# A change to a kernel

A Trainium2 kernel in Tile. Each change is traced through the code before it is run; then its result is given, and at the end why.

## The inputs

From the reference program:

~~~python
D_MODEL = 1024
BATCH = 1
SEQ = 1024
DEPTH = 1
GRID_W = 64
CTX_LEN = 256
N_MIXERS = 2
N_MOD = 6
NORM_EPS = 1e-6
NA_HEADS = 16
NA_HEAD_DIM = D_MODEL // NA_HEADS
NA_WIN_H = 8
NA_WIN_W = 16
HY_FILTER_WIDTH = 64
HY_EMB_DIM = 33
HY_BANDS = (HY_EMB_DIM - 1) // 2
HY_SHORT_WIDTH = 3
HY_DECAY_TARGET = 1e-2
HY_SHORT_DECAY_PCT = 0.3
HY_LONG_DECAY_PCT = 1.5
D_FF = 2816
FFN_CONV_WIDTH = 3
kernel_name = 'hybrid_na_hyena_diffusion_block'
~~~

The reference program's inputs, by name, type and shape:

~~~text
x: float32 [1, 1024, 1024]
c: float32 [1, 1024]
ctx: float32 [1, 256, 1024]
c_ctx: float32 [1024]
l0_w_mod: float32 [1024, 6144]
l0_b_mod: float32 [6144]
l0_norm1: float32 [1024]
l0_norm2: float32 [1024]
l0_na_w_qkv: float32 [1024, 3072]
l0_na_q_gain: float32 [64]
l0_na_k_gain: float32 [64]
l0_na_rpb: float32 [16, 15, 31]
l0_na_w_o: float32 [1024, 1024]
l0_ffn_w_up: float32 [1024, 5632]
l0_ffn_conv_w: float32 [3, 2816]
l0_ffn_conv_b: float32 [2816]
l0_ffn_w_down: float32 [2816, 1024]
l1_w_mod: float32 [1024, 6144]
l1_b_mod: float32 [6144]
l1_norm1: float32 [1024]
l1_norm2: float32 [1024]
l1_hy_w_in: float32 [1024, 3072]
l1_hy_b_in: float32 [3072]
l1_hy_short_w: float32 [3, 3072]
l1_hy_short_b: float32 [3072]
l1_hy_f_w1: float32 [33, 64]
l1_hy_f_b1: float32 [64]
l1_hy_f_w2: float32 [64, 64]
l1_hy_f_b2: float32 [64]
l1_hy_f_w3: float32 [64, 64]
l1_hy_f_b3: float32 [64]
l1_hy_f_wout: float32 [64, 2048]
l1_hy_f_freq: float32 [64]
l1_hy_d_bias: float32 [1024]
l1_hy_w_out: float32 [1024, 1024]
l1_hy_b_out: float32 [1024]
l1_ffn_w_up: float32 [1024, 5632]
l1_ffn_conv_w: float32 [3, 2816]
l1_ffn_conv_b: float32 [2816]
l1_ffn_w_down: float32 [2816, 1024]
~~~

## The kernel

This version passes the check below. Parts that the changes do not touch are left out, as marked.

~~~python
from contextlib import ExitStack
import numpy as np
import concourse.bass as bass
import concourse.tile as tile
from concourse import mybir
from concourse.masks import make_identity
from concourse._compat import with_exitstack
F32 = mybir.dt.float32
F32R = mybir.dt.float32r
AF = mybir.ActivationFunctionType
ALU = mybir.AluOpType
AX = mybir.AxisListType
PSUM = bass.MemoryType.PSUM
DRAM = bass.MemoryType.DRAM
P = 128
D = 1024
KC = D // P
SEQ = 1024
CTX = 256
ROWS, COLS = 16, 64
NB = 8
WH, WW = 8, 16
HEADS = 16
DH = 64
NPAIR = HEADS // 2
DFF = 2816
NF = DFF // P
EPS = 1e-6
SCALE = DH ** -0.5
NT = NB + CTX // P
TORD = [NB, NB + 1] + list(range(NB))
BIG = 1e30
HALF = 512
MW = 256
AHEAD = 1
# ... lines 36 to 41 stand in the diff
    nc = tc.nc
    PE, ACT, DVE, POOL, SP = nc.tensor, nc.scalar, nc.vector, nc.gpsimd, nc.sync
    def pool(name, bufs=1, space=None, side=None):
        kw = {}
        if space is not None:
            kw["space"] = space
        if side is not None:
            kw["side"] = side
        if space is not DRAM:
            kw["reuse_waits"] = "tile"
        return tc.tile_pool(name=name, bufs=bufs, **kw)
    def f(ap):
        return ap.bitcast(F32)
    xv = x.rearrange("(r b j) d -> b r j d", r=ROWS, b=NB, j=8)
    ov = out.rearrange("(r b j) d -> b r j d", r=ROWS, b=NB, j=8)
    const = ctx.enter_context(pool("const"))
    dram = ctx.enter_context(pool("dram", space=DRAM))
    ident = const.tile([P, P], F32, name="ident")
    make_identity(nc, ident)
    ones = const.tile([P, 1], F32, name="ones")
    POOL.memset(ones, 1.0)
    mhalf = const.tile([P, 4], F32, name="mhalf")
    POOL.memset(mhalf, -0.5)
    cc_sb = const.tile([P, KC, 2], F32, name="cc_sb")
    SP.dma_start(out=cc_sb, in_=cc)
    cs = const.tile([P, KC, 2], F32, name="cs")
    ACT.activation(cs, cc_sb, AF.Exp, scale=-1.0)
    DVE.tensor_scalar(cs, cs, 1.0, None, ALU.add)
    DVE.reciprocal(cs, cs)
    DVE.tensor_tensor(cs, cs, cc_sb, ALU.mult)
    c4 = const.tile([P, KC, 2, 2], F32R, name="c4")
    DVE.tensor_copy(c4[:, :, 0, :], cs)
    DVE.tensor_tensor(c4[:, :, 1, :], cs, f(c4[:, :, 0, :]), ALU.subtract)
    s1 = const.tile([P, KC, 2], F32, name="s1")
    b1 = const.tile([P, KC, 2], F32, name="b1")
    s2 = const.tile([P, KC], F32, name="s2")
# ... lines 78 to 88 stand in the diff
        htl[t] = slot(order[2 * i + 1], f"htl{t}", shape=(P, KC, P))
    wm = w_mod.rearrange("(k p) n -> p k n", p=P)
    wpool = ExitStack()
    wsb = wpool.enter_context(pool("wsb", side="right"))
    pstack = ctx.enter_context(ExitStack())
    ps = pstack.enter_context(pool("ps", space=PSUM))
    wq = {}
    wraw = {}
    def fetch_w(p, k):
        wraw[p, k] = wsb.tile([P, 3 * P], F32, tag="w", bufs=WB, name=f"wraw{p}_{k}")
        SP.dma_start(out=wraw[p, k], in_=w_qkv[p, k])
    def prep_w(p, k, raw=None):
        if raw is None:
            raw = wraw.pop((p, k))
        wh = wsb.tile([P, 3 * P], F32R, tag="w", bufs=WB, name=f"wh{p}_{k}")
        wl = wsb.tile([P, 3 * P], F32R, tag="w", bufs=WB, name=f"wl{p}_{k}")
        ACT.activation(wh, raw, AF.Copy)
        POOL.tensor_tensor(wl, raw, f(wh), ALU.subtract)
        wq[p, k] = (wh, wl)
    def norm_rows(t, sq, ss):
        ACT.activation(sq, t, AF.Square, accum_out=ss)
        DVE.tensor_scalar(ss, ss, 1.0 / D, EPS, ALU.mult, ALU.add)
        POOL.tensor_tensor(ss, ss, mhalf[:, 0:1], ALU.pow)
    att = ExitStack()
    sa = att.enter_context(pool("sa"))
    xin = {}
    def load_x(t):
        xt = sa.tile([P, D], F32, tag="pt", bufs=4, name=f"xt{t}")
        if t < NB:
            SP.dma_start(out=xt, in_=xv[t])
        else:
            SP.dma_start(out=xt, in_=ctxt[(t - NB) * P:(t - NB + 1) * P, :])
        xin[t] = xt
    def stats_x(t):
        ss = const.tile([P, 1], F32, tag="ss", bufs=3, name=f"ss{t}")
        norm_rows(xin[t], htl[t].rearrange("p a b -> p (a b)"), ss)
        DVE.tensor_scalar(xin[t], xin[t], ss, None, ALU.mult)
    def transpose_x(t):
        for g in range(2):
            pt = ps.tile([P, 4, P], F32, tag="tr", bufs=3, name=f"pt{t}_{g}")
            for k in range(4):
                PE.transpose(pt[:, k, :], xin[t][:, (4 * g + k) * P:(4 * g + k + 1) * P], ident)
            v = sa.tile([P, 4, P], F32, tag="p", bufs=4, name=f"hv{t}_{g}")
            j = 0 if t < NB else 1
            for k in range(4):
                kk = 4 * g + k
                sc, sh = s1[:, kk, j:j + 1], b1[:, kk, j:j + 1]
                if g == 0:
                    DVE.tensor_scalar(v[:, k, :], pt[:, k, :], sc, sh, ALU.mult, ALU.add)
                else:
                    ACT.activation(v[:, k, :], pt[:, k, :], AF.Identity, bias=sh, scale=sc)
            hh = hth[t][:, 4 * g:4 * g + 4, :]
            ACT.activation(hh, v, AF.Copy)
            (DVE if g == 0 else POOL).tensor_tensor(htl[t][:, 4 * g:4 * g + 4, :], v, f(hh), ALU.subtract)
    with pool("sm") as sm:
        segs = [1024, 1536, 0, 512]
        MB = 6
        mraw = {}
        def load_m(i):
            si, k2 = divmod(i, 4)
            mraw[i] = sm.tile([P, 2, HALF], F32, tag="mraw", bufs=MB, name=f"mraw{i}")
            SP.dma_start(out=mraw[i], in_=wm[:, 2 * k2:2 * k2 + 2, segs[si]:segs[si] + HALF])
        def load_w(i):
            raw = sm.tile([P, 2, 3 * P], F32, tag="wr0", bufs=4, name=f"wr0_{i}")
            SP.dma_start(out=raw, in_=w_qkv[0, 2 * i:2 * i + 2].rearrange("k p n -> p k n"))
            for k in range(2):
                prep_w(0, 2 * i + k, raw[:, k, :])
# ... lines 156 to 158 left out
        SP.dma_start(out=comb_sb, in_=comb)
        bcol = const.tile([P, 48], F32, name="bcol")
        SP.dma_start(out=bcol, in_=b_col)
        n1c = const.tile([P, KC], F32, name="n1c")
        SP.dma_start(out=n1c, in_=n1)
        n2c = const.tile([P, KC], F32, name="n2c")
        SP.dma_start(out=n2c, in_=n2)
        gain_sb = const.tile([P, 2], F32, name="gain_sb")
        SP.dma_start(out=gain_sb, in_=gains)
        cw = const.tile([P, NF, 3], F32, name="cw")
        SP.dma_start(out=cw, in_=conv_w)
        cb = const.tile([P, NF], F32, name="cb")
        SP.dma_start(out=cb, in_=conv_b)
        qg = const.tile([P, 1], F32, name="qg")
        DVE.tensor_scalar(qg, gain_sb[:, 0:1], -SCALE, None, ALU.mult)
# ... lines 174 to 176 left out
        pc = ps.tile([P, 2, KC, 2], F32, tag="po", bufs=1, name="pc")
        for si in range(4):
            pm = ps.tile([4, HALF], F32, tag="pq", bufs=2, name=f"pm{si}")
            for k2 in range(4):
                i = 4 * si + k2
                mh = sm.tile([P, 2, HALF], F32R, tag="mh", bufs=2, name=f"mh{i}")
                ml = sm.tile([P, 2, HALF], F32R, tag="ml", bufs=2, name=f"ml{i}")
                ACT.activation(mh, mraw[i], AF.Copy)
                DVE.tensor_tensor(ml, mraw[i], f(mh), ALU.subtract)
# ... lines 186 to 193 left out
                for k in range(2):
                    kk = 2 * k2 + k
                    lw = c4[:, kk, :, :].rearrange("p a b -> p (a b)")
                    PE.matmul(pm, lw, mh[:, k, :], start=(kk == 0), stop=False)
                    PE.matmul(pm, lw, ml[:, k, :], start=False, stop=(kk == KC - 1))
                if i in (13, 14):
                    stats_x(TORD[i - 13])
            row = sm.tile([4, HALF], F32, tag="mrow", bufs=1, name=f"mrow{si}")
            ACT.activation(row, pm, AF.Copy)
            for k in range(4):
                PE.matmul(pc[:, si // 2, 4 * (si % 2) + k, :], row[:, k * P:(k + 1) * P], comb_sb, start=True,
                          stop=True)
            if si == 1:
                DVE.tensor_tensor(s1, pc[:, 0], bcol[:, 8:16].unsqueeze(2).broadcast_to([P, KC, 2]), ALU.add)
                DVE.scalar_tensor_tensor(s1, s1, 1.0, n1c.unsqueeze(2).broadcast_to([P, KC, 2]), ALU.add, ALU.mult)
            if si == 3:
                DVE.tensor_tensor(b1, pc[:, 1], bcol[:, 0:8].unsqueeze(2).broadcast_to([P, KC, 2]), ALU.add)
        load_w(2)
        load_w(3)
    sb = att.enter_context(pool("att"))
    mi = sb.tile([P, 3 * P], F32, name="mi")
    SP.dma_start(out=mi, in_=mask_i)
    mr = sb.tile([P, ROWS], F32, name="mr")
    SP.dma_start(out=mr, in_=mask_r)
    bias = sb.tile([P, 5, 2 * P], F32, name="bias")
    POOL.memset(bias[:, 0, :], 0.0)
    pth, ptl = [], []
    def make_pt():
        for i in range(2):
            for l in (pth, ptl):
                l.append(sa.tile([P, 6, 2, P], F32R, tag="pt", bufs=4, name=f"pt{i}_{len(ptl)}"))
                POOL.memset(f(l[i][:, 0, 1, :]), 0.0)
                POOL.memset(f(l[i][:, 3, 0, :]), 0.0)
# ... lines 227 to 229 left out
    def qkv_gen(p):
        late = []
        for t in TORD:
            c0 = 0 if t < NB else P
            pq = ps.tile([P, 3 * P], F32, tag="pq", bufs=2, name=f"pq{p}_{t}")
            for k in range(KC):
                wh, wl = wq[p, k]
                PE.matmul(pq[:, c0:], hth[t][:, k, :], wh[:, c0:], start=(k == 0), stop=False)
                yield 1
                PE.matmul(pq[:, c0:], hth[t][:, k, :], wl[:, c0:], start=False, stop=False)
                yield 1
                PE.matmul(pq[:, c0:], htl[t][:, k, :], wh[:, c0:], start=False, stop=(k == KC - 1))
                if p + 1 == NPAIR and k == 0 and t in (2, 3, 4, 5):
                    wo_prep(t - 2)
# ... lines 244 to 246 left out
                if t == TORD[-1] and p + 1 < NPAIR:
                    prep_w(p + 1, k)
                    if k + WB - 16 < KC:
                        fetch_w(p + 1, k + WB - 16)
                yield 1
                if k == 3 and late:
                    for x in k_stack(p, late.pop()):
                        yield x
            n = (2 * P - c0) // DH
            sq = sb.tile([P, 4, DH], F32, tag="qsq", bufs=1, name=f"qsq{p}_{t}")
            ss = sb.tile([P, 4], F32, tag="qss", bufs=3, name=f"qss{p}_{t}")
            ACT.activation(sq[:, 4 - n:, :], pq[:, c0:2 * P].rearrange("p (h d) -> p h d", d=DH), AF.Square)
            DVE.tensor_reduce(ss[:, 4 - n:], sq[:, 4 - n:, :], axis=AX.X, op=ALU.add)
            DVE.tensor_scalar(ss[:, 4 - n:], ss[:, 4 - n:], 1.0 / DH, EPS, ALU.mult, ALU.add)
            POOL.tensor_tensor(ss[:, 4 - n:], ss[:, 4 - n:], mhalf[:, 4 - n:], ALU.pow)
            for h in range(2):
                v = sb.tile([P, 2, DH], F32R, tag="v", bufs=23, name=f"v{p}_{h}_{t}")
                pv = pq[:, 2 * P + h * DH:2 * P + (h + 1) * DH]
                ACT.activation(v[:, 0, :], pv, AF.Copy)
                DVE.tensor_tensor(v[:, 1, :], pv, f(v[:, 0, :]), ALU.subtract)
                vt[p, h, t] = v
                if t < NB:
                    q = sb.tile([P, 2, DH], F32, tag="q", bufs=14, name=f"q{p}_{h}_{t}")
                    DVE.tensor_tensor(q, pq[:, h * DH:(h + 1) * DH].unsqueeze(1).broadcast_to([P, 2, DH]),
                                      ss[:, h:h + 1].unsqueeze(2).broadcast_to([P, 2, DH]), ALU.mult)
                    qd[p, h, t] = q
            g, i = t // 2, t % 2
            if i == 0:
                kn[p, g] = sb.tile([P, 2, P], F32, tag="kn", bufs=2, name=f"kn{p}_{g}")
            DVE.tensor_tensor(kn[p, g][:, i, :].rearrange("p (h d) -> p h d", d=DH),
                              pq[:, P:2 * P].rearrange("p (h d) -> p h d", d=DH),
                              ss[:, 2:4].unsqueeze(2).broadcast_to([P, 2, DH]), ALU.mult)
            if t == TORD[0]:
                for h in range(2):
                    kst[p, h] = sb.tile([P, NT * P], F32R, tag="k", bufs=4, name=f"k{p}_{h}")
            if i == 1:
                late.append(g)
        for x in k_stack(p, late.pop()):
            yield x
    def k_stack(p, g):
        pt = ps.tile([P, 2, P], F32, tag="tr", bufs=3, name=f"kt{p}_{g}")
        for m in range(2):
            PE.transpose(pt[:, m, :], kn[p, g][:, m, :], ident)
        yield 2
        kdone.add((p, g))
        for h in range(2):
# ... lines 293 to 295 left out
            ACT.activation(ks[a:b], pt[a:b], AF.Copy, scale=kg[a:b])
            DVE.scalar_tensor_tensor(ks[o:o + DH], pt[a:b], kg[a:b], f(ks[a:b]), ALU.mult, ALU.subtract)
    def build_bias(hd):
        rt = sb.tile([P, 3, P], F32, tag="rpb", bufs=1, name=f"rpb{hd}")
        SP.dma_start(out=rt, in_=rpb_t[hd])
        m4 = mr.unsqueeze(2).broadcast_to([P, ROWS, 8])
        def part(i, j0):
            for j in range(2):
                POOL.tensor_tensor(bias[:, i, j * P:(j + 1) * P].rearrange("p (r c) -> p r c", c=8), m4,
                                   rt[:, j0 + j, :].rearrange("p (r c) -> p r c", c=8), ALU.subtract)
        part(3, 1)
        POOL.tensor_tensor(bias[:, 1:3, :].rearrange("p a b -> p (a b)")[:, :3 * P], mi,
                           rt.rearrange("p a b -> p (a b)"), ALU.subtract)
        part(4, 0)
    qst, pn, ctr = {}, {}, {}
    def stage_a(p, h, u):
        pt = ps.tile([P, 2, P], F32, tag="tr", bufs=3, name=f"qt{p}_{h}_{u}")
        for i in range(2):
            PE.transpose(pt[:, i, :], qd[p, h, 2 * u + i].rearrange("p a b -> p (a b)"), ident)
        qh = sb.tile([P, 2, P], F32R, tag="qh", bufs=2, name=f"qh{p}_{h}_{u}")
        ql = sb.tile([P, 2, P], F32R, tag="ql", bufs=2, name=f"ql{p}_{h}_{u}")
        ACT.activation(qh, pt, AF.Copy, scale=qg)
        DVE.scalar_tensor_tensor(ql, pt, qg, f(qh), ALU.mult, ALU.subtract)
        qst[p, h, u] = (qh, ql)
    def stage_b(p, h, t):
        qh, ql = qst[p, h, t // 2]
        lo, hi = max(t - 1, 0), min(t + 2, NB)
        nl = (hi - lo) * P
        s = ps.tile([P, 1024], F32, tag="s", bufs=1, name=f"s{p}_{h}_{t}")
        k = kst[p, h]
        for i, qq in enumerate((qh, ql)):
            PE.matmul(s[:, HALF:HALF + nl], qq[:, t % 2, :], k[:, lo * P:hi * P], start=(i == 0), stop=(i == 1))
            PE.matmul(s[:, HALF - CTX:HALF], qq[:, t % 2, :], k[:, SEQ:SEQ + CTX], start=(i == 0), stop=(i == 1))
        n = CTX + nl
        w = sa.tile([P, 640], F32, tag="p", bufs=4, name=f"p{p}_{h}_{t}")
        m = sb.tile([P, 3], F32, tag="m", bufs=4, name=f"m{p}_{h}_{t}")
        src, dst = s[:, CTX:CTX + n], w[:, :n]
        if t == 0 or t == NB - 1:
            e = 3 if t == 0 else 4
            bb = bias[:, 0:e + 1:e, :]
            src, dst = (a.rearrange("p (a b) -> p a b", b=CTX) for a in (src, dst))
        else:
            bb = bias.rearrange("p a b -> p (a b)")[:, :n]
        DVE.tensor_tensor_reduce(out=dst, in0=src, in1=bb, scale=1.0, scalar=3e38, op0=ALU.add, op1=ALU.min,
                                 accum_out=m[:, 0:1])
        ACT.activation(w[:, :n], w[:, :n], AF.Exp, bias=m[:, 0:1], scale=-1.0, accum_out=m[:, 1:2])
        DVE.reciprocal(m[:, 2:3], m[:, 1:2])
        POOL.tensor_tensor(w[:, :n], w[:, :n], m[:, 2:3].broadcast_to([P, n]), ALU.mult)
        pn[p, h, t] = w
    def stage_c(p, h, t):
        u, i = t // 2, t % 2
        lo, hi = max(t - 1, 0), min(t + 2, NB)
        nb = hi - lo
        b0 = lo - (2 * u - 1)
        w = pn.pop((p, h, t))
        th, tl = pth[u % 2], ptl[u % 2]
        pl = ps.tile([P, 3, P], F32, tag="tr", bufs=3, name=f"pl{p}_{h}_{t}")
        for j in range(nb):
            PE.transpose(pl[:, j, :], w[:, CTX + j * P:CTX + (j + 1) * P], ident)
        if i == 0:
            ctr[0] = ps.tile([P, 2, 2, P], F32, tag="tr", bufs=3, name=f"pc{p}_{h}_{u}")
        pc = ctr[0]
        for j in range(2):
            PE.transpose(pc[:, j, i, :], w[:, j * P:(j + 1) * P], ident)
        dh, dl = th[:, b0:b0 + nb, i, :], tl[:, b0:b0 + nb, i, :]
        ACT.activation(dh, pl[:, :nb, :], AF.Copy)
        DVE.tensor_tensor(dl, pl[:, :nb, :], f(dh), ALU.subtract)
        if i == 1:
            ACT.activation(th[:, 4:6], pc, AF.Copy)
            DVE.tensor_tensor(tl[:, 4:6], pc, f(th[:, 4:6]), ALU.subtract)
    def stage_d(p, h, u):
        th, tl = pth[u % 2], ptl[u % 2]
        po = ps.tile([P, 2 * P], F32, tag="po", bufs=1, name=f"po{p}_{h}_{u}")
        blks = [(j, 2 * u - 1 + j) for j in range(4) if 0 <= 2 * u - 1 + j < NB] + [(4, NB), (5, NB + 1)]
        for m, (j, kb) in enumerate(blks):
            v = vt[p, h, kb].rearrange("p a b -> p (a b)")
            PE.matmul(po, v, th[:, j].rearrange("p a b -> p (a b)"), start=(m == 0), stop=False)
            PE.matmul(po, v, tl[:, j].rearrange("p a b -> p (a b)"), start=False, stop=(m == len(blks) - 1))
        a, b = h * DH, (h + 1) * DH
        o = DH - a
        tmp = sb.tile([P, 2 * P], F32, tag="ot", bufs=1, name=f"ot{p}_{h}_{u}")
        res = sb.tile([P, 2 * P], F32, tag="or", bufs=2, name=f"or{p}_{h}_{u}")
        ACT.activation(tmp[a:b], po[o:o + DH], AF.Copy)
        DVE.tensor_tensor(res[a:b], po[a:b], tmp[a:b], ALU.add)
        SP.dma_start(out=o_dram[p, a:b, u * 2 * P:(u + 1) * 2 * P], in_=res[a:b])
    def mod_gen():
        order = [2, 3, 4, 5]
        for sgi in order:
            for hf in range(D // MW):
                s0 = sgi * D + hf * MW
                acc = sb.tile([P, MW], F32, tag="macc", bufs=1, name=f"macc{s0}")
                for k in range(KC):
                    raw = sb.tile([P, MW], F32, tag="mraw", bufs=2, name=f"mr{s0}_{k}")
                    SP.dma_start(out=raw, in_=wm[:, k, s0:s0 + MW])
                    if k == 0:
                        DVE.tensor_scalar(acc, raw, cs[:, k, 0:1], None, ALU.mult)
                    else:
                        DVE.scalar_tensor_tensor(acc, raw, cs[:, k, 0:1], acc, ALU.mult, ALU.add)
                    yield
                nk = MW // P
                if sgi in (2, 5):
                    pm = ps.tile([P, MW], F32, tag="tr", bufs=3, name=f"pmr{s0}")
                    br = sb.tile([1, MW], F32, tag="or", bufs=2, name=f"br{s0}")
                    SP.dma_start(out=br, in_=b_row[:, s0:s0 + MW])
                    PE.matmul(pm[0:1, :], ones, acc, start=True, stop=True)
                    DVE.tensor_tensor(br, pm[0:1, :], br, ALU.add)
                    gi = 0 if sgi == 2 else 1
                    SP.dma_start(out=g_dram[gi:gi + 1, hf * MW:(hf + 1) * MW], in_=br)
                else:
                    pm = ps.tile([P, nk], F32, tag="tr", bufs=3, name=f"pmc{s0}")
                    for k in range(nk):
                        PE.matmul(pm[:, k:k + 1], acc[:, k * P:(k + 1) * P], ones, start=True, stop=True)
                    dst = (b2 if sgi == 3 else s2)[:, nk * hf:nk * (hf + 1)]
                    DVE.tensor_tensor(dst, pm, bcol[:, sgi * 8 + nk * hf:sgi * 8 + nk * (hf + 1)], ALU.add)
                    if sgi == 4:
# ... lines 411 to 417 stand in the diff
            g1b.append(slot("gb", "g1b", F32))
            SP.dma_start(out=g1b[0], in_=g_dram[0:1, :].broadcast_to([P, D]))
        raw = slot("t4", f"wor{p}", F32)
        SP.dma_start(out=raw, in_=w_o[p * P:(p + 1) * P, :])
# ... lines 422 to 429 stand in the diff
        wo.append((wh, wl))
    def wo_part(t, half):
        raw = slot("r4", f"oraw{half}_{t}", F32, (P, HP, P))
        SP.dma_start(out=raw, in_=o_dram[half * HP:(half + 1) * HP, :, t * P:(t + 1) * P].rearrange("a p n -> p a n"))
        ohl = slot("t4", f"ohl{half}_{t}", shape=(P, 2, HP, P))
        oh, ol = ohl[:, 0], ohl[:, 1]
        ACT.activation(oh, raw, AF.Copy)
        DVE.tensor_tensor(ol, raw, f(oh), ALU.subtract)
        for hf in range(2):
            c = slice(hf * HALF, (hf + 1) * HALF)
            py = ps.tile([P, HALF], F32, tag="pq", bufs=2, name=f"py{half}_{t}_{hf}")
            for i in range(HP):
                wh, wl = wo[half * HP + i]
                PE.matmul(py, oh[:, i, :], wh[:, c], start=(i == 0), stop=False)
                PE.matmul(py, oh[:, i, :], wl[:, c], start=False, stop=False)
                PE.matmul(py, ol[:, i, :], wh[:, c], start=False, stop=(i == HP - 1))
# ... lines 446 to 458 stand in the diff
    fill = qkv_gen(0)
    load_x(TORD[3])
    stats_x(TORD[2])
    for i, t in enumerate(TORD):
        transpose_x(t)
        if i + 4 < NT:
            load_x(TORD[i + 4])
        if i + 3 < NT:
            stats_x(TORD[i + 3])
        if i >= AHEAD:
            while (0, 1, TORD[i - AHEAD]) not in vt:
                next(fill)
    make_pt()
    def filler(n):
        while n > 0:
            c = next(fill, None)
            if c is None:
                return
            n -= c
    def need(p, h, t):
        while (p, h, min(t + 1, NB - 1)) not in vt or (p, min(t + 1, NB - 1) // 2) not in kdone:
            filler(1)
    build_bias(0)
    need(0, 0, 1)
    stage_a(0, 0, 0)
    ns = len(steps)
    for si in range(ns + 4):
        if si < ns:
            p, h, t = steps[si]
            need(p, h, t)
            if h == 0 and t == 5:
                filler(10 ** 6)
                fill = qkv_gen(p + 1) if p + 1 < NPAIR else wo_first()
            stage_b(p, h, t)
            if t == NB - 1 and 2 * p + h + 1 < HEADS:
                build_bias(2 * p + h + 1)
        if si + 1 < ns and steps[si + 1][2] % 2 == 0:
            p, h, t = steps[si + 1]
            need(p, h, t)
            stage_a(p, h, t // 2)
        filler(6)
        if 0 <= si - 2 < ns:
            stage_c(*steps[si - 2])
        filler(5)
        if 0 <= si - 3 < ns and steps[si - 3][2] % 2 == 1:
            p, h, t = steps[si - 3]
            stage_d(p, h, t // 2)
        filler(5)
        next(mg, None)
        if si % 4:
            next(mg, None)
    for _ in mg:
        pass
    filler(10 ** 6)
# ... lines 513 to 540 stand in the diff
                kk = 4 * g + k
                if g == 0:
                    DVE.tensor_scalar(v[:, kk, :], pt[:, k, :], s2[:, kk:kk + 1], b2[:, kk:kk + 1], ALU.mult, ALU.add)
# ... lines 544 to 587 stand in the diff
            DVE.scalar_tensor_tensor(o, i, w, o, ALU.mult, ALU.add)
        tap(y8[:, :, 1:], g8[:, :, :7], w0)
        tap(y8[:, R:, 0:1], g8[:, :-R, 7:8], w0)
        tap(y8[:, 1:R, 0:1], g8[:, (NB - 1) * R:NB * R - 1, 7:8], w0)
        tap(y8[:, :, :7], g8[:, :, 1:], w2)
# ... lines 593 to 633 stand in the diff
    g = {k: np.asarray(v) for k, v in inputs.items()}
    ca = np.ascontiguousarray
    def col(v):
        return ca(v.reshape(-1, P).T)
    r, j = np.meshgrid(np.arange(ROWS), np.arange(8), indexing="ij")
    r, j = r.reshape(-1), j.reshape(-1)
    dr = r[None, :] - r[:, None]
    dc = np.stack([8 * b + j[None, :] - j[:, None] for b in (-1, 0, 1)], 1)
    r0 = np.clip(r - WH // 2, 0, ROWS - WH)
    okr = (np.arange(ROWS)[None, :] >= r0[:, None]) & (np.arange(ROWS)[None, :] < r0[:, None] + WH)
    okc = (dc >= -(WW // 2)) & (dc < WW // 2)
    ok = okr[:, r][:, None, :] & okc
    mask_i = np.where(ok, 0.0, BIG).astype(np.float32).reshape(P, 3 * P)
    mask_r = np.where(okr, 0.0, BIG).astype(np.float32)
    ir = np.clip(dr + WH - 1, 0, 2 * WH - 2)[:, None, :]
    ic = np.clip(dc + WW - 1, 0, 2 * WW - 2)
    rpb_t = ca(g["l0_na_rpb"][:, ir, ic])
    wq = g["l0_na_w_qkv"].reshape(KC, P, 3, NPAIR, P).transpose(3, 0, 1, 2, 4).reshape(NPAIR, KC, P, 3 * P)
    wu = g["l0_ffn_w_up"].reshape(KC, P, 2, NF, P).transpose(2, 3, 1, 0, 4)
    cc = np.stack([g["c"].reshape(-1), g["c_ctx"].reshape(-1)], -1).reshape(KC, P, 2).transpose(1, 0, 2)
    gains = np.stack([np.tile(g["l0_na_q_gain"], 2), np.tile(g["l0_na_k_gain"], 2)], -1)
    arrays = dict(
        x=g["x"].reshape(SEQ, D), ctxt=g["ctx"].reshape(CTX, D), cc=cc, w_mod=g["l0_w_mod"],
        b_col=col(g["l0_b_mod"]), b_row=g["l0_b_mod"].reshape(1, -1), n1=col(g["l0_norm1"]), n2=col(g["l0_norm2"]),
        w_qkv=wq, gains=gains, rpb_t=rpb_t, mask_i=mask_i, mask_r=mask_r, w_o=g["l0_na_w_o"], w_up=wu,
        conv_w=g["l0_ffn_conv_w"].reshape(3, NF, P).transpose(2, 1, 0), conv_b=col(g["l0_ffn_conv_b"]),
        w_down=g["l0_ffn_w_down"], comb=np.array([[1, 0], [0, 1], [1, 0], [0, 1]], np.float32))
    nc = _bacc.Bacc("TRN2", target_bir_lowering=False, num_devices=1)
    feeds, args = {}, {}
    for name, a in arrays.items():
        feeds[f"in_{name}_dram"] = ca(a)
        args[name] = nc.dram_tensor(f"in_{name}_dram", a.shape, mybir.dt.from_np(a.dtype), kind="ExternalInput").ap()
    args["out"] = nc.dram_tensor("out_0_dram", (SEQ, D), F32, kind="ExternalOutput").ap()
    with tile.TileContext(nc, schedule_with_timeline_sim=True) as tc:
        block_kernel(tc, **args)
    r = _run(nc, [feeds], core_ids=[0])
    return r.results[0]["out_0_dram"].reshape(1, SEQ, D)
~~~

## The check

Each version is built for the chip and then run in the instruction-level simulator with its race detector on. The run must end, and the outputs must be finite and agree with the reference within bounds. A version can fail by a data race, a semaphore race, a deadlock, NaN or inf, wrong values, a read of memory that it has not written, or a refusal by the build. The simulator fills memory that was never written with NaN and refuses most reads of bytes that still belong to an earlier tile. Tile gives a tile its slot at its first write; tiles of one tag take their slots in the order in which the code first writes them, while other ready work may be reordered; a deadlock over slots is found when the kernel is built.

## Change 1, to the kernel above

~~~diff
--- before.py
+++ after.py
@@ -36,6 +36,13 @@
 WB = 20
 FT = -2
 WS = 512
+TP = [0, 4, 1, 5, 2, 6, 3, 7]
+GROUPS = [2, 3, 3, 3]
+LA, LB = 3, 2
+DA, DB = (2, 1, 7), (2, 1, 7)
+UA = 6
+WORD = (1, 2, 6, 5, 7, 3, 4)
+DORD = (2, 1, 5, 6, 3, 7, 4)
 @with_exitstack
 def block_kernel(ctx, tc, x, ctxt, cc, w_mod, b_col, b_row, n1, n2, w_qkv, gains, rpb_t, mask_i, mask_r, w_o,
                  w_up, conv_w, conv_b, w_down, comb, out):
@@ -78,11 +85,13 @@
     b2 = const.tile([P, KC], F32, name="b2")
     o_dram = dram.tile([NPAIR, P, SEQ], F32, name="o_dram")
     g_dram = dram.tile([2, D], F32, name="g_dram")
+    x1_dram = dram.tile([NB, P, D], F32, name="x1_dram")
+    act_dram = dram.tile([NF // 2, P, 7, HALF], F32, name="act_dram")
     big = ctx.enter_context(pool("big", side="right"))
-    SLOTS = dict(gb=1, t4=2, wa=8, r4=1, rh=4, rl=4)
+    SLOTS = dict(gb=1, t4=2, wa=6, wx=2, r4=1, rh=4, rl=4)
     def slot(tag, name, dt=F32R, shape=(P, D)):
         return big.tile(list(shape), dt, tag=tag, bufs=SLOTS[tag], name=name)
-    order = ["gb", "t4", "t4"] + ["wa"] * 8 + ["r4"] + ["rh"] * 4 + ["rl"] * 4
+    order = ["gb", "t4", "t4"] + ["wa"] * 6 + ["wx"] * 2 + ["r4"] + ["rh"] * 4 + ["rl"] * 4
     hth, htl = {}, {}
     for i, t in enumerate(TORD):
         hth[t] = slot(order[2 * i], f"hth{t}", shape=(P, KC, P))
@@ -411,7 +420,7 @@
                         DVE.scalar_tensor_tensor(dst, dst, 1.0, n2c[:, nk * hf:nk * (hf + 1)], ALU.add, ALU.mult)
                 yield
     xpool = ctx.enter_context(ExitStack())
-    x1, wo, g1b = [], [], []
+    x1, wo, g1b, xsb = {}, [], [], []
     HP = NPAIR // 2
     def wo_prep(p):
         if not g1b:
@@ -422,8 +431,8 @@
         lo, hi = slice(0, WS), slice(WS, D)
         DVE.tensor_tensor(raw[:, lo], raw[:, lo], g1b[0][:, lo], ALU.mult)
         POOL.tensor_tensor(raw[:, hi], raw[:, hi], g1b[0][:, hi], ALU.mult)
-        wh = slot("wa" if p < HP else "rh", f"woh{p}")
-        wl = slot("wa" if p < HP else "rl", f"wol{p}")
+        wh = slot(("wa" if p < HP - 1 else "wx") if p < HP else "rh", f"woh{p}")
+        wl = slot(("wa" if p < HP - 1 else "wx") if p < HP else "rl", f"wol{p}")
         ACT.activation(wh, raw, AF.Copy)
         DVE.tensor_tensor(wl[:, lo], raw[:, lo], f(wh[:, lo]), ALU.subtract)
         POOL.tensor_tensor(wl[:, hi], raw[:, hi], f(wh[:, hi]), ALU.subtract)
@@ -446,13 +455,13 @@
             DVE.tensor_tensor(x1[t][:, c], py, x1[t][:, c], ALU.add)
     def wo_first():
         wpool.close()
-        xsb = xpool.enter_context(pool("xsb", side="right"))
-        x1.extend(xsb.tile([P, D], F32, name=f"x1_{t}") for t in range(NB))
-        for t in range(NB):
+        xsb.append(xpool.enter_context(pool("xsb", side="right")))
+        x1.update((t, xsb[0].tile([P, D], F32, tag="x1", bufs=NB, name=f"x1_{t}")) for t in TP)
+        for i, t in enumerate(TP):
             SP.dma_start(out=x1[t], in_=xv[t])
             wo_part(t, 0)
-            if t < HP:
-                wo_prep(HP + t)
+            if i < HP:
+                wo_prep(HP + i)
             yield 20
     steps = [(p, h, t) for p in range(NPAIR) for h in range(2) for t in range(NB)]
     mg = mod_gen()
@@ -513,28 +522,26 @@
     att.close()
     ff = ctx.enter_context(ExitStack())
     usb = ff.enter_context(pool("ffn"))
-    h2h = [usb.tile([P, KC, HALF], F32R, name=f"h2h{i}") for i in range(2)]
-    h2l = [usb.tile([P, KC, HALF], F32R, name=f"h2l{i}") for i in range(2)]
-    def prep_up(fc, part):
-        wh = slot("wa", f"uh{fc}_{part}", shape=(P, KC, P))
-        wl = slot("wa", f"ul{fc}_{part}", shape=(P, KC, P))
-        raw = slot("wa", f"uraw{fc}_{part}", F32, (P, KC, P))
-        SP.dma_start(out=raw, in_=w_up[part, fc])
-        for i in range(2):
-            c = slice(4 * i, 4 * i + 4)
-            ACT.activation(wh[:, c], raw[:, c], AF.Copy)
-            POOL.tensor_tensor(wl[:, c], raw[:, c], f(wh[:, c]), ALU.subtract)
-        return wh, wl
+    BT = {}
+    btags = ["bA"] * 12 + ["bB"] * 10 + ["wa"] * 6
+    for i, op in enumerate(WORD):
+        for j in range(4):
+            tag = btags[4 * i + j]
+            hl, kk = ("h", "l")[j // 2], j % 2
+            if tag == "wa":
+                BT[op, hl, kk] = slot(tag, f"b{op}{hl}{kk}", shape=(P, 2, HALF))
+            else:
+                BT[op, hl, kk] = usb.tile([P, 2, HALF], F32R, tag=tag, bufs=12 if tag == "bA" else 10,
+                                          name=f"b{op}{hl}{kk}")
     def h2_tile(t):
-        xn = slot("wa", f"xn{t}", F32)
+        SP.dma_start(out=x1_dram[t], in_=x1[t])
+        xn = slot("wx", f"xn{t}", F32)
         ss = const.tile([P, 1], F32, tag="ss", bufs=3, name=f"ss2{t}")
-        i, m = t // 4, t % 4
         norm_rows(x1[t], xn, ss)
         DVE.tensor_scalar(xn, x1[t], ss, None, ALU.mult)
-        v = xn.rearrange("p (k n) -> p k n", n=P)
+        v = x1[t].rearrange("p (k n) -> p k n", n=P)
         for g in range(2):
             pt = ps.tile([P, 4, P], F32, tag="tr", bufs=3, name=f"pt2{t}_{g}")
-            c = slice(4 * g, 4 * g + 4)
             for k in range(4):
                 PE.transpose(pt[:, k, :], xn[:, (4 * g + k) * P:(4 * g + k + 1) * P], ident)
             for k in range(4):
@@ -544,44 +551,102 @@
                 else:
                     ACT.activation(v[:, kk, :], pt[:, k, :], AF.Identity, bias=b2[:, kk:kk + 1],
                                    scale=s2[:, kk:kk + 1])
-            hh = h2h[i][:, c, m * P:(m + 1) * P]
-            ACT.activation(hh, v[:, c], AF.Copy)
-            DVE.tensor_tensor(h2l[i][:, c, m * P:(m + 1) * P], v[:, c], f(hh), ALU.subtract)
-    wup = {}
-    for t in range(NB):
+        return v
+    def split_b(op, m, src):
+        c = slice(m * P, (m + 1) * P)
+        for kk in range(2):
+            h, l = BT[op, "h", kk][:, :, c], BT[op, "l", kk][:, :, c]
+            r = src[:, 2 * kk:2 * kk + 2, :]
+            ACT.activation(h, r, AF.Copy)
+            DVE.tensor_tensor(l, r, f(h), ALU.subtract)
+    vv = {}
+    for t in TP:
         wo_part(t, 1)
-        h2_tile(t)
-        if t == 4:
-            wup[0, 1] = prep_up(0, 1)
-    wup[0, 0] = prep_up(0, 0)
-    g2b = slot("gb", "g2b", F32)
-    SP.dma_start(out=g2b, in_=g_dram[1:2, :].broadcast_to([P, D]))
-    acts, wds = {}, {}
-    def prep_down(fc):
-        wh = usb.tile([P, D], F32R, tag="dh", bufs=3, name=f"dh{fc}")
-        wl = usb.tile([P, D], F32R, tag="dl", bufs=3, name=f"dl{fc}")
-        for i in range(2):
-            raw = usb.tile([P, HALF], F32, tag="draw", bufs=2, name=f"draw{fc}_{i}")
-            c = slice(i * HALF, (i + 1) * HALF)
-            SP.dma_start(out=raw, in_=w_down[fc * P:(fc + 1) * P, c])
-            POOL.tensor_tensor(raw, raw, g2b[:, c], ALU.mult)
-            ACT.activation(wh[:, c], raw, AF.Copy)
-            POOL.tensor_tensor(wl[:, c], raw, f(wh[:, c]), ALU.subtract)
-        wds[fc] = (wh, wl)
-    def up_part(w, pu, split=False):
-        wh, wl = w
-        for i in ([0, 1] if split else [None]):
-            for k in range(KC):
-                for n, (ww, hh) in enumerate(((wh, h2h), (wh, h2l), (wl, h2h))):
-                    for j in ((0, 1) if i is None else (i,)):
-                        PE.matmul(pu[j], ww[:, k, :], hh[j][:, k, :], start=(k == 0 and n == 0),
-                                  stop=(k == KC - 1 and n == 2))
-    def up(fc):
-        pg = ps.tile([P, SEQ], F32, tag="s", bufs=1, name=f"pg{fc}")
-        up_part(wup.pop((fc, 1)), [pg[:, :HALF], pg[:, HALF:]], fc == 0)
-        y = slot("t4", f"y{fc}", F32)
-        ACT.activation(y, pg, AF.Identity, bias=cb[:, fc:fc + 1], scale=cw[:, fc, 1:2])
-        y8, g8 = (a.rearrange("p (m j) -> p m j", j=8) for a in (y, pg))
+        vv[t] = h2_tile(t)
+        if t < 4:
+            split_b(1, t, vv[t][:, :4])
+            split_b(2, t, vv[t][:, 4:])
+        else:
+            m = t - 4
+            b11, b21, b12, b22 = vv[m][:, :4], vv[m][:, 4:], vv[t][:, :4], vv[t][:, 4:]
+            split_b(3, m, b22)
+            POOL.tensor_tensor(b22, b22, b12, ALU.subtract)
+            DVE.tensor_tensor(b12, b12, b11, ALU.subtract)
+            POOL.tensor_tensor(b11, b22, b11, ALU.add)
+            DVE.tensor_tensor(b21, b21, b11, ALU.subtract)
+            split_b(7, m, b22)
+            split_b(5, m, b12)
+            split_b(6, m, b11)
+            split_b(4, m, b21)
+    NP2 = NF // 2
+    lo_, hi_ = slice(0, HALF), slice(HALF, SEQ)
+    uraw, uop = {}, {}
+    parts = [(i, part) for i in range(NP2) for part in (1, 0)]
+    useq = [(0, 1, 1), (0, 1, 2), (0, 0, 1), (0, 0, 2)] + [(0, part, op) for part in (1, 0) for op in WORD[2:]]
+    useq += [(i, part, op) for i, part in parts[2:] for op in WORD]
+    cnt = [0]
+    def xslot(name, dt=F32, shape=(P, 2, HALF)):
+        return xsb[0].tile(list(shape), dt, tag="x1", bufs=NB, name=name)
+    def raw_up(i, part):
+        r = [xslot(f"ur{i}_{part}_{m}") for m in range(3)]
+        for m in range(2):
+            SP.dma_start(out=r[m], in_=w_up[part, 2 * i + m].rearrange("p (a k) n -> p a (k n)", a=2))
+        a11, a12, a21, a22, t1, t2 = (r[m // 2][:, m % 2] for m in range(6))
+        DVE.tensor_tensor(t1, a21, a22, ALU.add)
+        DVE.tensor_tensor(a21, a11, a21, ALU.subtract)
+        DVE.tensor_tensor(t2, t1, a11, ALU.subtract)
+        uraw[i, part] = {1: a11, 2: a12, 6: t2, 5: t1, 7: a21, 3: a12, 4: a22}
+    def prep_up(i, part, op):
+        if (i, part) == (0, 1) and op in (1, 2):
+            s = xslot(f"u{i}_{part}_{op}", F32R)
+        else:
+            s = slot(("rh", "rl")[cnt[0] % 2], f"u{i}_{part}_{op}", shape=(P, 2, HALF))
+            cnt[0] += 1
+        r = uraw[i, part]
+        if op == 3:
+            DVE.tensor_tensor(r[3], r[2], r[6], ALU.subtract)
+        ACT.activation(s[:, 0], r[op], AF.Copy)
+        POOL.tensor_tensor(s[:, 1], r[op], f(s[:, 0]), ALU.subtract)
+        uop[i, part, op] = s
+        if op == 4 and parts.index((i, part)) + 2 < len(parts):
+            raw_up(*parts[parts.index((i, part)) + 2])
+    def up_mm(s, op, bank, start):
+        w = s.rearrange("p a (k n) -> p a k n", n=P)
+        for k in range(4):
+            bh, bl = (BT[op, hl, k // 2][:, k % 2, :] for hl in ("h", "l"))
+            for n, (a, b) in enumerate(((w[:, 0, k], bh), (w[:, 0, k], bl), (w[:, 1, k], bh))):
+                PE.matmul(bank, a, b, start=(start and k == 0 and n == 0), stop=(k == 3 and n == 2),
+                          skip_group_check=True)
+    def up_part(i, part, p1, res):
+        if part:
+            x, y, z = (ps.tile([P, HALF], F32, tag="tr", bufs=3, name=f"pg{i}_{j}") for j in range(3))
+        else:
+            x, y, z = (ps.tile([P, HALF], F32, tag=tg, bufs=n, name=f"pa{i}_{j}")
+                       for j, (tg, n) in enumerate((("pq", 2), ("pq", 2), ("po", 1))))
+        tmp = slot("r4", f"tmp{i}_{part}", F32, (P, 2, HALF))
+        u2, u3 = tmp[:, 0], tmp[:, 1]
+        def put(row, c, bank, other):
+            o = res[row][:, c]
+            if part and other is None:
+                ACT.activation(o, bank, AF.Copy)
+            elif part:
+                DVE.tensor_tensor(o, bank, other, ALU.add)
+            elif other is None:
+                DVE.tensor_tensor(o, bank, o, ALU.mult)
+            else:
+                DVE.tensor_tensor(other, bank, other, ALU.add)
+                DVE.tensor_tensor(o, other, o, ALU.mult)
+        for op in WORD:
+            bank = {2: z, 5: y, 3: y}.get(op, x)
+            up_mm(uop.pop((i, part, op)), op, bank, op in (1, 2, 5))
+            if op in (1, 6, 7):
+                ACT.activation({1: p1, 6: u2, 7: u3}[op], bank, AF.Copy)
+            else:
+                put(*{2: (0, lo_, z, p1), 5: (1, hi_, y, u3), 3: (0, hi_, y, u2), 4: (1, lo_, x, None)}[op])
+            yield
+    def conv(fc, g, y):
+        ACT.activation(y, g, AF.Identity, bias=cb[:, fc:fc + 1], scale=cw[:, fc, 1:2])
+        y8, g8 = (a.rearrange("p (m j) -> p m j", j=8) for a in (y, g))
         w0, w2 = cw[:, fc, 0:1], cw[:, fc, 2:3]
         R = ROWS
         def tap(o, i, w):
@@ -593,41 +658,130 @@
         tap(y8[:, :-R, 7:8], g8[:, R:, 0:1], w2)
         tap(y8[:, (NB - 1) * R:NB * R - 1, 7:8], g8[:, 1:R, 0:1], w2)
         ACT.activation(y, y, AF.Gelu)
-        if fc + 1 < NF:
-            wup[fc + 1, 1] = prep_up(fc + 1, 1)
-        pa = [ps.tile([P, HALF], F32, tag="tr", bufs=3, name=f"pa{fc}_{i}") for i in range(2)]
-        up_part(wup.pop((fc, 0)), pa)
-        for i in range(2):
-            c = slice(i * HALF, (i + 1) * HALF)
-            DVE.tensor_tensor(y[:, c], pa[i], y[:, c], ALU.mult)
-        ah = slot("rh", f"ah{fc}")
-        al = slot("rl", f"al{fc}")
-        ACT.activation(ah, y, AF.Copy)
-        DVE.tensor_tensor(al, y, f(ah), ALU.subtract)
-        acts[fc] = (ah, al)
-        if fc + 1 < NF:
-            wup[fc + 1, 0] = prep_up(fc + 1, 0)
-        prep_down(fc)
-    def down(f0):
-        last = f0 + 2 >= NF
-        for t in range(NB):
-            for hf in range(2):
-                c = slice(hf * HALF, (hf + 1) * HALF)
-                pd = ps.tile([P, HALF], F32, tag="pq", bufs=2, name=f"pd{f0}_{t}_{hf}")
-                for i in range(2):
-                    ah, al = (a[:, t * P:(t + 1) * P] for a in acts[f0 + i])
-                    wh, wl = (a[:, c] for a in wds[f0 + i])
-                    PE.matmul(pd, ah, wh, start=(i == 0), stop=False)
-                    PE.matmul(pd, ah, wl, start=False, stop=False)
-                    PE.matmul(pd, al, wh, start=False, stop=(i == 1))
-                DVE.tensor_tensor(x1[t][:, c], pd, x1[t][:, c], ALU.add)
-            if last:
-                SP.dma_start(out=ov[t], in_=x1[t])
-    for fc in range(NF):
-        up(fc)
-        if fc >= 2 and fc % 2 == 0:
-            down(fc - 2)
-    down(NF - 2)
+    AI = {1: 0, 2: 1, 4: 2, 5: 3, 6: 4, 7: 5, 3: 6}
+    def finish(i, y):
+        SP.dma_start(out=act_dram[i, :, 0, :], in_=y[0][:, lo_])
+        SP.dma_start(out=act_dram[i, :, 1:3, :], in_=y[1].rearrange("p (a b) -> p a b", b=HALF))
+        sa_ = slot("wx", f"sa{i}", F32, (P, 2, HALF))
+        sb_ = slot("wx", f"sb{i}", F32, (P, 2, HALF))
+        DVE.tensor_tensor(sa_[:, 0], y[0][:, hi_], y[1][:, hi_], ALU.add)
+        DVE.tensor_tensor(sa_[:, 1], sa_[:, 0], y[0][:, lo_], ALU.subtract)
+        DVE.tensor_tensor(sb_[:, 0], y[0][:, lo_], y[0][:, hi_], ALU.subtract)
+        DVE.tensor_tensor(sb_[:, 1], y[1][:, lo_], sa_[:, 1], ALU.subtract)
+        SP.dma_start(out=act_dram[i, :, 3:5, :], in_=sa_)
+        SP.dma_start(out=act_dram[i, :, 5:7, :], in_=sb_)
+    raw_up(0, 1)
+    prep_up(0, 1, 1)
+    prep_up(0, 1, 2)
+    raw_up(0, 0)
+    nprep, gens, g, y = 2, {}, {}, {}
+    for k, (i, part, op) in enumerate(useq):
+        while nprep < min(k + 1 + UA, len(useq)):
+            prep_up(*useq[nprep])
+            nprep += 1
+        if (i, part) not in gens:
+            if part:
+                p1 = slot("gb", f"p1_{i}", F32, (P, 2, HALF))
+                g[i] = [slot("wx", f"g{i}_{m}", F32) for m in range(2)]
+                y[i] = [slot("t4", f"y{i}_{m}", F32) for m in range(2)]
+            gens[i, part] = up_part(i, part, p1[:, 1 - part], g[i] if part else y[i])
+        next(gens[i, part])
+        if op == WORD[-1]:
+            if part:
+                for m in range(2):
+                    conv(2 * i + m, g[i][m], y[i][m])
+            else:
+                finish(i, y[i])
+    g2b = slot("gb", "g2b", F32)
+    SP.dma_start(out=g2b, in_=g_dram[1:2, :].broadcast_to([P, D]))
+    xt = ps.tile([P, 2, HALF], F32, tag="s", bufs=1, name="dx")
+    tr = [ps.tile([P, HALF], F32, tag="tr", bufs=3, name=f"dtr{j}") for j in range(3)]
+    pq = [ps.tile([P, HALF], F32, tag="pq", bufs=2, name=f"dpq{j}") for j in range(2)]
+    po = ps.tile([P, HALF], F32, tag="po", bufs=1, name="dpo")
+    X = [xt[:, 0], xt[:, 1], tr[0], tr[1]]
+    Y = [pq[0], pq[1], po, tr[2]]
+    acc = []
+    groups, c0 = [], 0
+    for n in GROUPS:
+        groups.append(list(range(c0, c0 + n)))
+        c0 += n
+    seq = [(n, op) for n in range(len(groups)) for op in DORD]
+    raws, opa, opb = {}, {}, {}
+    rt = [0]
+    def load_raw(c):
+        for m in range(2):
+            if rt[0] % 14 < 8:
+                r = xsb[0].tile([P, D], F32, tag="x1", bufs=NB, name=f"dr{c}_{m}")
+            else:
+                r = slot("wa", f"dr{c}_{m}", F32)
+            rt[0] += 1
+            fc = 2 * c + m
+            SP.dma_start(out=r, in_=w_down[fc * P:(fc + 1) * P, :])
+            POOL.tensor_tensor(r, r, g2b, ALU.mult)
+            raws[c, m] = r
+    def prep_a(q):
+        n, op = seq[q]
+        for c in groups[n]:
+            s = usb.tile([P, 2, HALF], F32R, tag="bA", bufs=12, name=f"da{c}_{op}")
+            SP.dma_start(out=f(s[:, 1]), in_=act_dram[c, :, AI[op], :])
+            ACT.activation(s[:, 0], f(s[:, 1]), AF.Copy)
+            (DVE if op in DA else POOL).tensor_tensor(s[:, 1], f(s[:, 1]), f(s[:, 0]), ALU.subtract)
+            opa[op, c] = s
+    def prep_b(q):
+        n, op = seq[q]
+        if op == 2:
+            for g_ in ([0, 1] if n == 0 else [n + 1]):
+                if g_ < len(groups):
+                    for c in groups[g_]:
+                        load_raw(c)
+        for c in groups[n]:
+            s = usb.tile([P, 2, HALF], F32R, tag="bB", bufs=10, name=f"db{c}_{op}")
+            r0, r1 = raws[c, 0], raws[c, 1]
+            b11, b12, b21, b22 = r0[:, lo_], r0[:, hi_], r1[:, lo_], r1[:, hi_]
+            if op == 5:
+                DVE.tensor_tensor(b12, b12, b11, ALU.subtract)
+            if op == 6:
+                DVE.tensor_tensor(b12, b22, b12, ALU.subtract)
+            if op == 7:
+                DVE.tensor_tensor(b22, b12, b11, ALU.subtract)
+            if op == 4:
+                DVE.tensor_tensor(b21, b21, b12, ALU.subtract)
+            src = {2: b21, 1: b11, 5: b12, 6: b12, 3: b22, 7: b22, 4: b21}[op]
+            ACT.activation(s[:, 0], src, AF.Copy)
+            (DVE if op in DB else POOL).tensor_tensor(s[:, 1], src, f(s[:, 0]), ALU.subtract)
+            opb[op, c] = s
+    def down_mm(q):
+        n, op = seq[q]
+        start, cs_, bank = op in (2, 1, 5), groups[n], (Y if op in (2, 5, 3) else X)
+        row, col = {2: (0, 0), 1: (0, 0), 5: (1, 1), 6: (0, 1), 3: (0, 1), 7: (1, 1), 4: (1, 0)}[op]
+        last = n == len(groups) - 1
+        for j in range(4):
+            o = bank[j]
+            for ci, c in enumerate(cs_):
+                a, b = opa[op, c], opb[op, c]
+                ah, al = (a[:, i, j * P:(j + 1) * P] for i in range(2))
+                PE.matmul(o, ah, b[:, 0], start=(start and ci == 0), stop=False, skip_group_check=True)
+                PE.matmul(o, ah, b[:, 1], start=False, stop=False, skip_group_check=True)
+                PE.matmul(o, al, b[:, 0], start=False, stop=(ci == len(cs_) - 1), skip_group_check=True)
+            t = j + 4 * row
+            d = acc[t][:, col * HALF:(col + 1) * HALF]
+            DVE.tensor_tensor(d, o, d, ALU.add)
+            if last and op in (1, 3, 7, 4):
+                SP.dma_start(out=ov[t, :, :, col * HALF:(col + 1) * HALF], in_=d)
+    for q in range(LB):
+        prep_b(q)
+    for q in range(LA):
+        prep_a(q)
+    for t in range(NB):
+        a_ = slot(("rh", "rl")[t % 2], f"acc{t}", F32)
+        SP.dma_start(out=a_, in_=x1_dram[t])
+        acc.append(a_)
+    for q in range(len(seq)):
+        if q + LB < len(seq):
+            prep_b(q + LB)
+        if q + LA < len(seq):
+            prep_a(q + LA)
+        down_mm(q)
 def kernel(**inputs):
     import concourse.bacc as _bacc
     from concourse.bass_utils import run_bass_kernel_spmd as _run
~~~

### Trace

1. The hunks, in order.
   - Constants: `TP`, `GROUPS`, `LA`, `LB`, `UA`, `WORD = (1, 2, 6, 5, 7, 3, 4)`, `DORD`.
   - DRAM tiles `x1_dram` and `act_dram`; tag `wa` goes from 8 to 6 and a new tag `wx` has 2.
   - `wo_prep` puts weight 3 in `wx`; `x1` becomes a dict of tag `x1` with 8 buffers, visited in the order `TP`.
   - The h2 tiles become `BT`, seven operands of four tiles in `bA` (12), `bB` (10) and `wa` (6); `h2_tile` writes its result back into `x1[t]`, and `split_b` fills `BT`.
   - The up projection becomes seven products per pair of chunks (`raw_up`, `prep_up`, `up_mm`, `up_part`), driven by `useq`; `finish` stores operands to `act_dram`.
   - The down projection becomes seven products per group, added into `acc` tiles in `rh`/`rl`.

2. Slots of `big`. `order` has 1+2+6+2+1+4+4 = 20 entries, for 10 hth and 10 htl tiles: correct. `wo_prep(0..2)` uses 6 `wa`, `wo_prep(3)` uses 2 `wx`, and 4..7 use `rh`/`rl`, 4 each. This fits.

3. Space in the last phase: `big` holds 20 × 4096 = 81920 bytes, xsb 8 × 4096 = 32768, ffn 22 × 4096 = 90112. That is 204800 bytes, or 200 KiB; const is about 2 KiB (ident 512, cw 264, bcol 192, the rest small). The Trainium skill's SBUF page gives about 208 KiB usable, so it fits.

4. Is the algebra of the activations right? For m = 0, with `b11, b21` from tile 0 and `b12, b22` from tile 4: b22 becomes B22−B12 (T3), b12 becomes B12−B11 (T1), b11 becomes T3+B11 (T2), b21 becomes B21−T2. `split_b(3, m, b22)` reads B22 before it changes, and operands 1 and 2 were split at t = 0. `x1[t]` is overwritten after its DMA to `x1_dram` and its norm reads; Tile tracks those. The weights: t1 = A21+A22, a21 = A11−A21, t2 = t1−A11, and op 3 takes A12−t2. Products 1..7 are Winograd's, product 4 with its sign turned. Correct.

5. What does `up_part` need of them? Bank x receives op 1 (P1), op 6 (U2 = P1+P6), op 7 (U3 = U2+P7), op 4. Bank y receives 5 and then 3; z receives 2. The results: C11 = P2+P1, C12 = P5+P3+U2, C22 = P5+U3, C21 = x after 4. The banks are separate, with `start` at 1, 2 and 5, so the has_written clear of one, which the Trainium skill's PSUM page says covers a whole bank, does not reach another.

6. When is u3 written, and when is it read? The writer that fills it is `ACT.activation({1: p1, 6: u2, 7: u3}[op], bank, AF.Copy)` at op 7. The reader is `put(*{... 5: (1, hi_, y, u3) ...}[op])` at op 5. `for op in WORD` runs 1, 2, 6, 5, 7, 3, 4, so op 5 is fourth and op 7 fifth. For part 1, op 5 executes `DVE.tensor_tensor(o, bank, other, ALU.add)` with `other = tmp[:, 1]`. By then `tmp` has been written only in its first half, by op 6. Its second 2 KiB are unwritten under this name. In slot `r4` the previous tile is `oraw1_7`, of 4 × 128 floats = 2 KiB, which covers only the first half; the bytes behind it date from an hth or htl tile. Nothing in the printed lines writes them between. The read is of bytes not this tile's, on every schedule, in every one of the 22 parts.

7. Is there an earlier such read? `useq` begins (0,1,1), (0,1,2), (0,0,1), (0,0,2), then part 1's remaining ops. At k = 3, part 0 op 2 runs `put(0, lo_, z, p1)` with `res = y[0]`: `DVE.tensor_tensor(other, bank, other, ALU.add)`, then `DVE.tensor_tensor(o, other, o, ALU.mult)` with `o` = `y[0][0][:, 0:512]`. The writer of `y` is `conv`, called only when `op == WORD[-1]` with part 1, at k = 8. So `y0_0` in tag `t4` is read before any write; its slot last held an `ohl` tile. `conv` later overwrites that product, too. A second fault of the same kind, met before step 6's in program order.

8. Could a slot deadlock at build come before either? `x1`: 3 for `ur0_1`, 2 operands, 3 for `ur0_0` = 8 of 8. `ur1_1` needs 3 more, after `prep_up(0,1,4)`, which is the last read of `ur0_1`. No cycle. `rh`/`rl`: at trip k at most k+7 operands are prepared and k consumed, so 7 live over 8 alternating slots. `wx`: g0, g1 die in `conv`; sa, sb follow in `finish`. `gb`: p1 per pair, then g2b after the last. `bA` in the down phase: at most 4 ops × 3 = 12 of 12; `bB`: 3 × 3 = 9 of 10. `raws`: 4+6, then 6, 6 over 14 slots, and group n+1 loads at op 2 of group n, after group n−1's last `prep_b`. No deadlock shows.

9. PSUM: tr 3, pq 2, po 1, s 2 banks make 8. In the down phase X takes s and two tr, Y takes pq, po and the third tr; eight distinct banks. Closed.

10. The down algebra: X carries P1, U2, U3, then U3+P4; Y carries P2, then P5, then P5+P3. Adding P1 and P2 to C11, U2 and Y at op 3 to C12, P5 and U3 to C22, X at op 4 to C21 is right. `AI` maps slices 0, 1, 2, 3, 4, 5, 6 to ops 1, 2, 4, 5, 6, 7, 3, agreeing with `finish`. Weights: at op 7, b22 = T2−B11 = T3, after op 3 copied B22. Correct. The new POOL operands are all in SBUF; the PSUM reads are on ACT and DVE, one each.

11. Weighing: steps 6 and 7 are certain on any schedule, since both follow program order. The simulator should refuse a read of `t4` bytes at (0,0,2), and of `r4` bytes at op 5. If such a read were let through, the outputs would be wrong, as a lesser possibility. The forecast is a read of another tile's or unwritten bytes.

Verdict before the run: it reads memory that it has not written, or goes out of bounds (chance of passing: 3 in 100).

### Result

The version read memory that it had not written, or went out of bounds.

~~~text
RuntimeError: Attempt to read data for sbuf tensor y0_0_10417 (id: 1640) accessed memory that's potentially conflicting with
  - ohl1_3_10231 (line 93, id: 1617)
~~~

## Trying a fix

Step 7 found this fault: the refused tensor `y0_0_10417` is the `y0_0` that it says is multiplied before `conv` writes it, and `ohl1_3_10231` is the earlier `t4` tile whose bytes it meets. Step 6's fault, `u3` read at op 5 before op 7 writes it, needs mending too.

~~~diff
--- before.py
+++ after.py
@@ -42,5 +42,5 @@
 DA, DB = (2, 1, 7), (2, 1, 7)
 UA = 6
-WORD = (1, 2, 6, 5, 7, 3, 4)
+WORD = (1, 2, 6, 7, 5, 3, 4)
 DORD = (2, 1, 5, 6, 3, 7, 4)
 @with_exitstack
@@ -642,6 +642,8 @@
             if op in (1, 6, 7):
                 ACT.activation({1: p1, 6: u2, 7: u3}[op], bank, AF.Copy)
-            else:
-                put(*{2: (0, lo_, z, p1), 5: (1, hi_, y, u3), 3: (0, hi_, y, u2), 4: (1, lo_, x, None)}[op])
+                if op == 6:
+                    put(0, lo_, z, p1)
+            elif op != 2:
+                put(*{5: (1, hi_, y, u3), 3: (0, hi_, y, u2), 4: (1, lo_, x, None)}[op])
             yield
     def conv(fc, g, y):
~~~

Part 0 now first touches `y` at op 6, trip k = 9, after `conv` at k = 8, while all four early products stay early. Op 7 now fills `u3` before op 5 reads it. Bank z and `p1` simply live until op 6; no later tile needs them sooner. `BT` keeps its 12, 10 and 6 tiles, and seven live operands still fit `rh`/`rl`. The untested down phase and the left-out lines are the remaining risk. Chance of passing: 85 in 100.

The patched version passed the check.

The pass confirms that the later product and the new `WORD` order together leave no refused read and no wrong value in the simulator; neither hunk was tested alone, and the patched version was not run on a chip. The patch cures both faults and keeps the early start of part 0. It gives up the early release of bank z and of `p1`: the `put` waits for op 6 in all 22 parts, though only part 0 of the first pair needs it.

## Why change 1 failed

The deciding rule is the stated check: the simulator refuses most reads of bytes that still belong to an earlier tile. An operation that multiplies in place reads its output tile, so it cannot be that tile's first write. Before the change, `up` filled `y` from `pg` and ran the taps and Gelu before it issued part 0's products, so the order of the code protected the product.

The second fault falls under the same rule. The half of `tmp` for `u3` has to be written at op 7 before op 5 adds it, and a write to the other half of the tile does not supply it.

A chip would be harmed too: by the code, stale bytes are multiplied, then `conv` overwrites the product, so that quarter of the first pair's result lacks its up factor (not run).

The trace in hindsight. The forecast was right, and step 7 decided it. Step 6 found a second real fault, which the first run stopped too early to test; the patched version mends it by putting op 7 before op 5. Recounted: 20 slots, 204800 bytes, 22 parts, 7 operands live, 12 and 9 tiles and 8 banks all hold. The failing version reached the simulator, so step 8's finding of no deadlock at build holds. The patched version has the same down phase, and its pass supports steps 9 and 10 in the simulator.

To carry over. When a change interleaves two parts of a loop by an explicit sequence, write out the first trips by index and check, for each operand that is read and written in place, that its producer's trip comes earlier. Do the same within one part for each temporary that one product leaves for another.
